# Transformer block with mixed token mixers and a gated feed-forward network

A Trainium2 kernel in Tile, and a series of changes to it. Each change is traced through the code, then its result is given.

The kernel normalises its input and projects it to delta-rule heads, linear-recurrence blocks and pooling groups, multiplies by the output weights, adds the residual, and runs a gated feed-forward network with a final norm. A product with a projection weight matrix is three PE matmuls over high and low float32r parts, which ScalarE and VectorE split into SBUF. `UpProjection` forms each of the 48 up-projection blocks from seven half-size products, one per slot. Functions deferred in `todo` run at the start of a later slot, and coroutines are polled on a modelled clock, which fixes where their instructions stand in the code. The framework sets all semaphores, and the `acc` tags of pool `ffn`, one slot each, pass from residuals to up-projection tiles to down-projection accumulators.

## The inputs

The reference program's inputs, by name, type and shape:

~~~text
x: float32 [1, 512, 2048]
norm1_w: float32 [1, 2048]
w_in: float32 [1, 2048, 5132]
pool_w: float32 [1, 4, 128, 128]
pool_b: float32 [1, 4, 128]
pool_scale: float32 [1, 512]
gdn_conv_w: float32 [1, 4, 2304]
gdn_a_log: float32 [1, 6]
gdn_dt_bias: float32 [1, 6]
gdn_norm_w: float32 [1, 128]
lru_conv_w: float32 [1, 4, 768]
lru_conv_b: float32 [1, 768]
lru_wa: float32 [1, 6, 128, 128]
lru_ba: float32 [1, 768]
lru_wx: float32 [1, 6, 128, 128]
lru_bx: float32 [1, 768]
lru_lambda: float32 [1, 768]
w_out: float32 [1, 2048, 2048]
norm2_w: float32 [1, 2048]
ffn_up: float32 [1, 2048, 12288]
ffn_conv_w: float32 [1, 3, 6144]
ffn_down: float32 [1, 6144, 2048]
final_norm_w: float32 [2048]
~~~

## The kernel

This version passes the check below. Parts that the changes do not touch are left out, as marked.

~~~python
from contextlib import ExitStack
import numpy as np
import concourse.bass as bass
import concourse.tile as tile
from concourse import mybir
F32 = mybir.dt.float32
F32R = mybir.dt.float32r
BF16 = mybir.dt.bfloat16
I32 = mybir.dt.int32
AF = mybir.ActivationFunctionType
ALU = mybir.AluOpType
AX = mybir.AxisListType
PSUM = bass.MemoryType.PSUM
DRAM = bass.MemoryType.DRAM
P = 128
S = 512
D = 2048
KT = D // P
NC = S // P
H = 6
NB = 6
NG = 4
WINS = (2, 4, 8, 16)
NFF = 48
EPS = 1e-6
NT = 11
NW = 4
_W = [("gcw", 72), ("lcw", 24), ("lcb", 6), ("lba", 6), ("lbx", 6), ("lam", 6), ("pb", 4), ("psc", 4),
      ("gnw", 1), ("fcw", 144), ("n2", 16), ("nf", 16)]
COL = {}
# ... lines 31 to 34 left out
NPRM = _o
U0, Q0, K0, V0, Z0, A0, XR0, GR0 = 0, 512, 1280, 2048, 2816, 3584, 3596, 4364
COL0 = {"u": U0, "q": Q0, "k": K0, "v": V0, "z": Z0, "xr": XR0, "gr": GR0}
ORDER = []
# ... lines 39 to 42 left out
UNITS = [(_k, _i, COL0[_k] + P * _i) for _k, _i in ORDER]
NU = len(UNITS)
KORDER = [0, 1, 2, 3] + [10 + i for i in range(6)] + [4 + i for i in range(6)]
HT, HK = S // 2, KT // 2
BLOCKS, SUMS = ["a11", "a12", "a22"], ["s3", "s1", "s2", "s4"]
DORD = [d + 8 * i for d in range(8) for i in range(2)]
G = 2
T_R, T_S, T_T = 0.216, 0.218, 0.109
INV_WAIT = 22.0
DOWN_GAP = 1.2
ND = 4
NWARM = 14
Y1, Y2, Y3 = 2.2, 2.8, 2.2
MANUAL = {mybir.EngineType.PE, mybir.EngineType.SP}
def bc(ap, n):
    return ap.unsqueeze(2).broadcast_to([ap.shape[0], ap.shape[1], n])
class Body:
    def __init__(self, tc, io):
        self.tc, self.nc, self.io = tc, tc.nc, io
        self.now, self.cos, self.polling = 0.0, [], False
    def spawn(self, gen):
        self.cos.append([self.now, gen])
        self.poll()
    def poll(self):
        if self.polling:
            return
        self.polling = True
        for co in list(self.cos):
            if co[0] <= self.now and co in self.cos:
                try:
                    d = next(co[1])
                    co[0] = self.now + d
                except StopIteration:
                    self.cos.remove(co)
        self.polling = False
    def step(self, dt):
        self.now += dt
        self.poll()
    def ensure(self, cond):
        while not cond():
            self.now = max(self.now, min(c[0] for c in self.cos))
            self.poll()
    def mm_s(self, out, lhsT, rhs):
        self.nc.tensor.matmul(out, lhsT, rhs, start=True, stop=True)
        self.now += T_S
    def tr_s(self, out, in_):
        self.nc.tensor.transpose(out, in_, self.ident)
        self.now += T_T
    def rsqrt(self, out, a, tag, n, iters=3):
        nc = self.nc
        y = self.sm.tile([P, n], F32, tag=f"rs_y{n}", name=f"{tag}_y", bufs=3)
        t = self.sm.tile([P, n], F32, tag=f"rs_t{n}", name=f"{tag}_t", bufs=3)
        nc.vector.tensor_scalar(t.bitcast(I32), a.bitcast(I32), 1, None, op0=ALU.logical_shift_right)
        nc.vector.tensor_scalar(y.bitcast(I32), t.bitcast(I32), -1, 0x5F3759DF, op0=ALU.mult, op1=ALU.add)
        for i in range(iters):
            nc.vector.scalar_tensor_tensor(out=t, in0=y, scalar=-0.5, in1=y, op0=ALU.mult, op1=ALU.mult)
            nc.vector.tensor_tensor(out=t, in0=t, in1=a, op=ALU.mult)
            nc.vector.scalar_tensor_tensor(out=out if i == iters - 1 else y, in0=t, scalar=1.5, in1=y,
                                           op0=ALU.add, op1=ALU.mult)
    def softplus(self, pool, out, x, n, tag, sign=1.0):
        nc = self.nc
        ab = pool.tile([P, n], F32, tag=f"{tag}a", name=f"{tag}_abs")
        u = pool.tile([P, n], F32, tag=f"{tag}u", name=f"{tag}_u")
        s = pool.tile([P, n], F32, tag=f"{tag}s", name=f"{tag}_s")
        z = pool.tile([P, n], F32, tag=f"{tag}z", name=f"{tag}_z")
# ... lines 108 to 121 left out
    def token_rstd(self, ssum, pool, tag, out):
        nc = self.nc
        n = ssum.shape[1] // P
        pt = self.aux.tile([P, S], F32, tag="aux", name=f"ps_{tag}")
        for c in range(n):
            nc.tensor.matmul(pt[:, c:c + 1], ssum[:, c * P:(c + 1) * P], self.ones[:, 0:1], start=True, stop=True)
            self.now += 0.43
        ms = pool.tile([P, n], F32, tag=f"ms{n}", name=f"ms_{tag}")
        nc.vector.tensor_scalar(ms, pt[:, 0:n], 1.0 / D, EPS, op0=ALU.mult, op1=ALU.add)
        rt = pool.tile([P, n], F32, tag=f"rt{n}", name=f"rt_{tag}")
        self.rsqrt(rt, ms, tag, n)
        yield 3.5
        ps = self.aux.tile([P, S], F32, tag="aux", name=f"{tag}_ps")
        for c in range(n):
            self.mm_s(ps[:, c * P:(c + 1) * P], rt[:, c:c + 1].broadcast_to([P, P]), self.ident)
        nc.scalar.copy(out=out, in_=ps[:, 0:n * P])
        self.rtok = rt
    def prep(self, src, name, pre="w"):
        nc = self.nc
        raw = self.wp.tile([P, 1024], F32, tag="raw", name=f"raw_{name}", bufs=3)
        nc.sync.dma_start(out=raw, in_=src)
        pool, n = (self.wp, NW) if pre == "w" else (self.wd, ND)
        hi = pool.tile([P, 1024], F32R, tag=pre + "hi", name=f"hi_{name}", bufs=n)
        lo = pool.tile([P, 1024], F32R, tag=pre + "lo", name=f"lo_{name}", bufs=n)
        nc.scalar.copy(out=hi, in_=raw)
        nc.vector.tensor_tensor(out=lo, in0=raw, in1=hi.bitcast(F32), op=ALU.subtract)
        return hi, lo
    def prep_half(self, src, i, name):
        return self.prep(src[:, 8 * i:8 * i + 8, :].rearrange("p k c -> p (k c)"), f"{name}_{i}")
    def prep_unit(self, src, name):
        return [self.prep_half(src, i, name) for i in range(2)]
    def mm3(self, ps, hi, lo, sl, a, b, start, stop):
        nc = self.nc
        nc.tensor.matmul(ps, hi[:, sl], a, start=start, stop=False)
        nc.tensor.matmul(ps, hi[:, sl], b, start=False, stop=False)
        nc.tensor.matmul(ps, lo[:, sl], a, start=False, stop=stop)
    def gemm(self, units, ah, al, before=None):
        for kt in range(KT):
            if before is not None:
                before(kt)
            sl = slice((kt % 8) * P, (kt % 8) * P + P)
            for ps, wts in units:
                hi, lo = wts[kt // 8]
                self.mm3(ps, hi, lo, sl, ah[kt], al[kt], kt == 0, kt == KT - 1)
                self.step(3 * T_R)
    def prm(self, name, i=0):
        return self.prmt[:, COL[name] + i:COL[name] + i + 1]
    def square_into(self, ssum, x, pool, d, tag, bufs, eng):
        nc = self.nc
        if d == 0:
            nc.scalar.activation(ssum, x, AF.Square)
            return
        sq = pool.tile([P, ssum.shape[1]], F32, tag=tag, name=f"sq{d}", bufs=bufs)
        nc.scalar.activation(sq, x, AF.Square)
        eng.tensor_tensor(out=ssum, in0=ssum, in1=sq, op=ALU.add)
    def split(self, x, n, name, scale=None):
        nc = self.nc
        h = self.ap_.tile([P, S], F32R, tag=f"ah{n}", name=f"{name}h{n}")
        l = self.ap_.tile([P, S], F32R, tag=f"al{n}", name=f"{name}l{n}")
        if scale is None:
            nc.scalar.copy(out=h, in_=x)
            nc.vector.tensor_tensor(out=l, in0=x, in1=h.bitcast(F32), op=ALU.subtract)
        else:
            nc.scalar.activation(h, x, AF.Copy, scale=scale)
            nc.vector.scalar_tensor_tensor(out=l, in0=x, scalar=scale, in1=h.bitcast(F32),
                                           op0=ALU.mult, op1=ALU.subtract)
        return h, l
    def run(self):
        tc, nc, io = self.tc, self.nc, self.io
        with ExitStack() as ctx:
            pool = lambda name, **k: ctx.enter_context(tc.tile_pool(name=name, **k))
# ... lines 193 to 200 left out
            self.prmt = cp.tile([P, NPRM], F32, name="prmt")
            cst = cp.tile([P, 4, P], F32, name="cst")
# ... lines 203 to 206 left out
    def psum(self, name):
        return self.mm.tile([P, S], F32, tag="mm", name=name)
    def auxt(self, name):
        return self.aux.tile([P, NC, P], F32, tag="aux", name=name)
    def tmp(self, name, shape=None, dt=F32):
        return self.tp.tile(shape or [P, S], dt, tag="t", name=name, bufs=NT)
    def parts(self, x, hi, lo):
        self.nc.scalar.copy(out=hi, in_=x)
        self.nc.vector.tensor_tensor(out=lo, in0=x, in1=hi.bitcast(F32), op=ALU.subtract)
    def in_phase(self):
        tc, nc, io = self.tc, self.nc, self.io
        with ExitStack() as ctx:
            pool = lambda name, **k: ctx.enter_context(tc.tile_pool(name=name, **k))
# ... lines 220 to 230 left out
            wab2 = [self.gp.tile([P, 8, P], F32R, tag=("LT", "T")[i], name=f"wab2_{i}", bufs=1) for i in range(2)]
# ... lines 232 to 236 left out
            n1 = g1.tile([P, KT], F32, name="n1")
# ... lines 238 to 281 left out
            self.rstd = g1.tile([P, S], F32, name="rstd1b")
            self.rcnt = g1.tile([P, NG, 16], F32, name="rcnt")
# ... lines 284 to 289 left out
            for n in range(2, NU):
# ... lines 291 to 297 left out
                if n == NU - 3:
                    for b in range(NB):
                        self.ensure(lambda: 10 + b in self.y)
                        t = self.gp.tile([P, S], F32, tag=("kbT", "qT")[b % 2], name=f"yr{b}", bufs=(4, 3)[b % 2])
# ... lines 302 to 306 left out
            def take(kt):
                for n in range(len(self.ah), min(KT, kt + 3)):
                    k = KORDER[n]
                    if n > kt and k not in self.y:
                        break
                    self.ensure(lambda: k in self.y)
                    h, l = self.split(self.y[k], n, "y")
                    self.ah.append(h)
                    self.al.append(l)
# ... lines 316 to 335 left out
    def evac(self, ps, name):
        x1 = self.tmp(f"x1_{name}")
        self.nc.vector.tensor_tensor(out=x1, in0=ps, in1=self.rstd, op=ALU.mult)
        return x1
    def conv(self, x1, out, wname, i, K, bias=None):
        nc = self.nc
        w = lambda k: self.prm(wname, i * K + k)
        if bias is None:
            nc.scalar.activation(out, x1, AF.Copy, scale=w(K - 1))
        else:
            nc.scalar.activation(out, x1, AF.Identity, bias=bias, scale=w(K - 1))
        for d in range(1, K):
            nc.vector.scalar_tensor_tensor(out=out[:, d:], in0=x1[:, :S - d], scalar=w(K - 1 - d), in1=out[:, d:],
                                           op0=ALU.mult, op1=ALU.add)
    def gdn_gates(self, ssum, psab):
        nc, g1, io = self.nc, self.g1, self.io
        n = NC * H
        sel = g1.tile([P, 12], F32, name="sel")
        nc.sync.dma_start(out=sel, in_=io["sel"])
        hb = g1.tile([P, 2, H], F32, name="hb")
# ... lines 356 to 361 left out
        pst = self.aux.tile([P, S], F32, tag="aux", name="ps_ab")
# ... lines 363 to 368 left out
        t3 = lambda nm: g1.tile([P, NC, H], F32, name=nm)
        f2 = lambda t: t.rearrange("p c h -> p (c h)")
        beta, g, x, ea = t3("beta"), t3("g"), t3("gx"), g1.tile([P, 1, H], F32, name="ea")
# ... lines 372 to 378 left out
        psg = self.aux.tile([P, S], F32, tag="aux", name="ps_g")
# ... lines 380 to 382 left out
        G = g1.tile([P, 2, NC, H], F32, name="G")
        nc.vector.tensor_copy(G.rearrange("p a c h -> p (a c h)"), psg[:, 0:2 * n])
        eG = g1.tile([P, 2, NC, H], F32, name="eG")
# ... lines 386 to 393 left out
    def wait(self, cond, d=0.7):
        while not cond():
            yield d
    def gdn_front(self, kind, h, ps):
# ... lines 398 to 407 left out
        else:
            yield from self.wait(lambda: has(h - 2, "at") if kind == "k" else has(h - 3, "o"))
            t = gp.tile([P, S], F32, tag=f"{kind}T", name=f"{kind}T{h}", bufs=3 if kind == "q" else 2)
        nc.scalar.activation(t, cv, AF.Silu)
        yield 12.0
        yield from self.wait(lambda: self.gates_ready)
        yield from self.wait(lambda: has(h - 4, "o") if kind == "k" else kind == "q" or has(h - 2, "o"))
        tok = self.auxt(f"tok_{kind}{h}")
        for c in range(NC):
            self.tr_s(tok[:, c, :], t[:, c * P:(c + 1) * P])
        if kind == "v":
            bv = gp.tile([P, NC, P], F32, tag="bv", name=f"bv{h}", bufs=2)
# ... lines 420 to 423 left out
        ss = gp.tile([P, NC], F32, tag=f"ss_{kind}", name=f"ss_{kind}{h}", bufs=2)
# ... lines 425 to 427 left out
        r = gp.tile([P, NC], F32, tag=f"r_{kind}", name=f"r_{kind}{h}", bufs=4)
        self.rsqrt(r, ss, f"r_{kind}{h}", NC)
        if kind == "q":
            nc.vector.tensor_scalar(r, r, float(P) ** -0.5, None, op0=ALU.mult)
            hd["rq"], hd["q"] = r, t
            yield from self.wait(lambda: "ft" in hd and has(h - 2, "o"))
            pa = self.auxt(f"ps_at{h}")
            for c in range(NC):
                self.mm_s(pa[:, c, :], hd["k"][:, c * P:(c + 1) * P], t[:, c * P:(c + 1) * P])
            at = gp.tile([P, NC, P], F32, tag="at", name=f"at{h}", bufs=2)
# ... lines 438 to 440 left out
        br = gp.tile([P, NC], F32, tag="br", name=f"br{h}", bufs=2)
# ... lines 442 to 444 left out
        dr = gp.tile([P, NC], F32, tag="dr", name=f"dr{h}", bufs=2)
        nc.vector.tensor_tensor(out=dr, in0=r, in1=self.eD[:, :, h], op=ALU.mult)
        kd = gp.tile([P, NC - 1, P], F32, tag="kd", name=f"kd{h}", bufs=4)
# ... lines 448 to 452 left out
        ft = gp.tile([P, NC, P], F32, tag="ft", name=f"ft{h}", bufs=2)
# ... lines 454 to 462 left out
        kbT = gp.tile([P, NC, P], F32, tag="kbT", name=f"kbT{h}", bufs=4)
# ... lines 464 to 467 left out
        if "LT" not in pr:
            pr["LT"] = gp.tile([P, 2 * NC, P], F32, tag="LT", name=f"LT{h // 2}", bufs=1)
# ... lines 470 to 474 left out
    def gdn_pair(self, p):
# ... lines 476 to 478 left out
        LT = self.pr[p]["LT"]
        d1 = self.dr.tile([4, 2 * NC, 32, 32], F32, tag="d1", name=f"d1_{p}", bufs=2)
# ... lines 481 to 483 left out
        ll = gp.tile([32, 32, 32], F32, tag="T", name=f"ll{p}", bufs=1)
        nc.gpsimd.dma_start(out=ll.rearrange("p s c -> p (s c)"), in_=d1.rearrange("b n s c -> (b n) (s c)"))
        tl = gp.tile([32, 32, 32], F32, tag="tl", name=f"tl{p}", bufs=1)
        nc.gpsimd.memset(tl, 0.0)
        nc.gpsimd.memset(tl.rearrange("p s c -> p (s c)")[:, 0:1024:33], 1.0)
        tm = gp.tile([32, 256], F32, tag="tm", name=f"tm{p}", bufs=1)
# ... lines 490 to 497 left out
        d2 = self.dr.tile([4, 2 * NC, 32, 32], F32, tag="d2", name=f"d2_{p}", bufs=2)
        nc.gpsimd.dma_start(out=d2.rearrange("b n s c -> (b n) (s c)"), in_=tl.rearrange("p s c -> p (s c)"))
        T = gp.tile([P, 2 * NC, P], F32, tag="T", name=f"T{p}", bufs=1)
# ... lines 501 to 506 left out
        TT = gp.tile([P, 2 * NC, P], F32, tag="TT", name=f"TT{p}", bufs=1)
# ... lines 508 to 513 left out
    def tri_inverse(self, h, LT, T, TT):
        nc = self.nc
        for lev in (32, 64):
# ... lines 517 to 519 left out
            X = self.tmp(f"X{h}_{lev}", [P, NC, P])
# ... lines 521 to 535 left out
    def gdn_scan(self, h):
# ... lines 537 to 541 left out
        mo = gp.tile([P, NC], F32, tag="mo", name=f"mo{h}", bufs=2)
        sq = self.tmp(f"sqo{h}", [P, NC, P])
        st = None
        small = lambda tag, nm: self.tp.tile([P, P], F32, tag=tag, name=nm, bufs=3 if tag == "st" else 2)
# ... lines 546 to 582 left out
        t = gp.tile([P, NC], F32, tag="mo2", name=f"mo2{h}", bufs=2)
# ... lines 584 to 586 left out
        fac = gp.tile([P, NC], F32, tag="fac", name=f"fac{h}", bufs=2)
# ... lines 588 to 594 left out
        yt = self.yp.tile([P, S], F32, name=f"y_gdn{h}")
        nc.scalar.activation(yt, pt.rearrange("p c d -> p (c d)"), AF.Copy, scale=self.prm("gnw"))
        hd["o"] = yt
    def z_gate(self, h, ps):
        nc, hd = self.nc, self.hd[h]
        x1 = self.evac(ps, f"z{h}")
        sz = self.tmp(f"sz{h}")
        nc.scalar.activation(sz, x1, AF.Silu)
        yield from self.wait(lambda: "o" in hd)
        nc.vector.tensor_tensor(out=hd["o"], in0=hd["o"], in1=sz, op=ALU.mult)
        self.y[4 + h] = hd["o"]
    def lru_consts(self):
        nc, g1 = self.nc, self.g1
        n = NB
        sp = g1.tile([P, n], F32, name="lsp")
        self.softplus(g1, sp, self.prmt[:, COL["lam"]:COL["lam"] + n], n, "spl", sign=-1.0)
        self.sc, self.nsc = g1.tile([P, n], F32, name="lsc"), g1.tile([P, n], F32, name="lnsc")
        nc.vector.tensor_scalar(self.sc, sp, -8.0, None, op0=ALU.mult)
        nc.vector.tensor_scalar(self.nsc, sp, 8.0, None, op0=ALU.mult)
    def lru_front(self, b, ps):
# ... lines 615 to 617 left out
        x1 = self.evac(ps, f"xr{b}")
        xc = self.tmp(f"xc{b}")
        self.conv(x1, xc, "lcw", b, 4, bias=self.prm("lcb", b))
        w2 = self.tmp(f"w2_{b}", [P, 2, 2 * P], F32R)
        self.parts(wl.rearrange("p a c -> p (a c)"), w2[:, 0, :], w2[:, 1, :])
        xh, xl = self.tmp(f"xch{b}", dt=F32R), self.tmp(f"xcl{b}", dt=F32R)
        self.parts(xc, xh, xl)
        yield 12.0
        gates = []
        for gi, bn in enumerate(("lba", "lbx")):
            pg = self.aux.tile([P, S], F32, tag="aux", name=f"ps_l{b}_{gi}")
# ... lines 629 to 631 left out
            nc.scalar.activation(t, pg, AF.Sigmoid, bias=self.prm(bn, b))
            gates.append(t)
        r, i = gates
        nc.gpsimd.tensor_tensor(out=i, in0=i, in1=xc, op=ALU.mult)
        a = self.tmp(f"la{b}")
        nc.scalar.activation(a, r, AF.Exp, scale=self.sc[:, b:b + 1])
        nc.scalar.activation(r, r, AF.Tanh, scale=self.nsc[:, b:b + 1])
        a2 = self.tmp(f"la2{b}")
        nc.gpsimd.tensor_tensor(out=a2, in0=a, in1=a, op=ALU.mult)
        nc.vector.scalar_tensor_tensor(out=a2, in0=a2, scalar=1.0, in1=r, op0=ALU.add, op1=ALU.mult)
        nc.scalar.activation(a2, a2, AF.Sqrt)
        nc.vector.memset(a2[:, 0:1], 1.0)
        nc.vector.tensor_tensor(out=i, in0=i, in1=a2, op=ALU.mult)
        hh = self.tmp(f"lh{b}")
        nc.vector.tensor_tensor_scan(out=hh, data0=a, data1=i, initial=0.0, op0=ALU.mult, op1=ALU.add)
        self.lh[b] = hh
    def lru_gate(self, b, ps):
        nc = self.nc
        x1 = self.evac(ps, f"gr{b}")
        nc.scalar.activation(x1, x1, AF.Gelu_apprx_tanh)
        yield from self.wait(lambda: b in self.lh)
        yl = self.tmp(f"yl{b}")
        nc.vector.tensor_tensor(out=yl, in0=self.lh[b], in1=x1, op=ALU.mult)
        y = self.dr.tile([P, S], F32, name=f"y_lru{b}")
        nc.gpsimd.dma_start(out=y, in_=yl)
        self.y[10 + b] = y
    def pool_mixer(self, g, ps):
# ... lines 659 to 673 left out
        w2 = self.tmp(f"wp2_{g}", [P, 2, P], F32R)
        self.parts(wp, w2[:, 0, :], w2[:, 1, :])
        dh, dl = self.tmp(f"pdh{g}", dt=F32R), self.tmp(f"pdl{g}", dt=F32R)
        self.parts(d, dh, dl)
        yield 9.0
        pp = self.aux.tile([P, S], F32, tag="aux", name=f"ps_p{g}")
        self.mm3(pp, w2[:, 0, :], w2[:, 1, :], slice(0, P), dh, dl, True, True)
        self.now += 3 * T_R
        y = self.gp.tile([P, S], F32, tag=("kT", "ft")[g % 2], name=f"y_pool{g}", bufs=2)
        nc.vector.tensor_scalar(y, pp, self.prm("pb", g), self.prm("psc", g), op0=ALU.add, op1=ALU.mult)
        self.y[g] = y
    def out_phase(self):
        tc, nc, io = self.tc, self.nc, self.io
        with ExitStack() as ctx:
            pool = lambda name, **k: ctx.enter_context(tc.tile_pool(name=name, **k))
            g2 = pool("g2", bufs=1)
            ep = self.ep = pool("ffn", bufs=1)
            xp = []
            for p in range(HK):
                t = ep.tile([P, 2, S], F32, tag=f"acc{2 * p}", name=f"xp{p}")
                nc.sync.dma_start(out=t, in_=io["xT"].rearrange("q (i k) s -> q k i s", i=2)[:, p])
                xp.append(t)
            res = lambda d: xp[d % HK][:, d // HK, :]
            x1d = self.dr.tile([P, KT, S], F32, name="x1d")
            ssum = g2.tile([P, S], F32, tag="ssum", name="ssum2")
            rstd = g2.tile([P, S], F32, tag="rstd", name="rstd2")
            self.forms = {f: [None] * HK for f in BLOCKS + SUMS}
            free = [f"{t}{n}" for n in range(KT) for t in ("ah", "al")]
            tt = nc.vector.tensor_tensor
            st = {}
            def act_tile(name, shape):
                return self.ap_.tile(shape, F32R, tag=free.pop(0), name=name)
            def sums(p):
                big = p == HK - 1
                xs = ep.tile([P, 2, S], F32, tag="acc12" if big else "r3", name=f"xs{p}")
                for i in range(2):
                    nc.scalar.activation(xs[:, i, :], res(p + 8 * i), AF.Copy, scale=self.prm("n2", p + 8 * i))
                t = st[p] = ep.tile([P, 4, HT], F32, tag="acc8" if big else "r1", name=f"st{p}", bufs=1 if big else 2)
                a11, a21, a12, a22 = xs[:, 0, 0:HT], xs[:, 0, HT:S], xs[:, 1, 0:HT], xs[:, 1, HT:S]
                tt(out=t[:, 1, :], in0=a21, in1=a22, op=ALU.subtract)
                tt(out=t[:, 2, :], in0=t[:, 1, :], in1=a11, op=ALU.subtract)
                tt(out=t[:, 3, :], in0=t[:, 2, :], in1=a12, op=ALU.add)
                tt(out=t[:, 0, :], in0=a11, in1=a21, op=ALU.subtract)
            def split_sums(p):
                t = st.pop(p)
                if p < HK - 2:
                    fh, fl = (ep.tile([P, 4, HT], F32R, tag=f"ea{2 * p + i}", name=f"fs{i}_{p}") for i in range(2))
                    nc.scalar.copy(out=fh, in_=t)
                    tt(out=fl, in0=t, in1=fh.bitcast(F32), op=ALU.subtract)
                    for i, f in enumerate(SUMS):
                        self.forms[f][p] = fh[:, i, :], fl[:, i, :]
                    return
                for n in range(2):
                    fh, fl = (act_tile(f"fs{i}_{p}_{n}", [P, 2, HT]) for i in range(2))
                    nc.scalar.copy(out=fh, in_=t[:, 2 * n:2 * n + 2, :])
                    tt(out=fl, in0=t[:, 2 * n:2 * n + 2, :], in1=fh.bitcast(F32), op=ALU.subtract)
                    for i in range(2):
                        self.forms[SUMS[2 * n + i]][p] = fh[:, i, :], fl[:, i, :]
            def split_block(x, h, l, d):
                nc.scalar.activation(h, x, AF.Copy, scale=self.prm("n2", d))
                nc.vector.scalar_tensor_tensor(out=l, in0=x, scalar=self.prm("n2", d), in1=h.bitcast(F32),
                                               op0=ALU.mult, op1=ALU.subtract)
            def first_block(p):
                t = act_tile(f"fa_{p}", [P, 2, HT])
                split_block(res(p)[:, 0:HT], t[:, 0, :], t[:, 1, :], p)
                self.forms["a11"][p] = t[:, 0, :], t[:, 1, :]
            def second_blocks(p):
                h, l = (act_tile(f"fb{i}_{p}", [P, S]) for i in range(2))
                split_block(res(p + 8), h, l, p + 8)
                self.forms["a12"][p] = h[:, 0:HT], l[:, 0:HT]
                self.forms["a22"][p] = h[:, HT:S], l[:, HT:S]
            def out_done(d, ps):
                tt(out=res(d), in0=res(d), in1=ps, op=ALU.add)
                nc.gpsimd.dma_start(out=x1d[:, d, :], in_=res(d))
            def squares(d, eng, tag="r1", bufs=2):
                if d == 0:
                    nc.scalar.activation(ssum, res(d), AF.Square)
                    return
                sq = ep.tile([P, S], F32, tag=tag, name=f"sq{d}", bufs=bufs)
                nc.scalar.activation(sq, res(d), AF.Square)
                eng.tensor_tensor(out=ssum, in0=ssum, in1=sq, op=ALU.add)
            def finished(n, ps):
                d = DORD[n]
                out_done(d, ps)
                squares(d, nc.gpsimd)
                if d >= HK:
                    sums(d - HK)
                    if d - HK < HK - 2:
                        split_sums(d - HK)
            def norm2():
                yield 5.0
                yield from self.token_rstd(ssum, g2, "n2", rstd)
            for n in range(2):
                finished(n, self.first_out[n])
            wts = self.out_w
            wts += [[] for _ in range(KT - len(wts))]
            half = lambda n, i: wts[n].append(self.prep_half(io["w_out"][DORD[n]], i, f"o{n}"))
            for n in range(2, KT - 2):
                ps = self.psum(f"ps_o{n}")
                self.gemm([(ps, wts[n])], self.ah, self.al)
                if n + 2 < KT - 2:
                    half(n + 2, 0)
                    half(n + 2, 1)
                elif n + 2 == KT - 2:
                    half(KT - 2, 0)
                    half(KT - 1, 0)
                else:
                    half(KT - 2, 1)
                    half(KT - 1, 1)
# ... lines 783 to 787 left out
            def during(kt):
# ... lines 789 to 794 left out
                p = {4: 0, 5: 1, 7: 2, 8: 3, 10: 4, 11: 5, 13: 6}.get(kt)
                if p is not None:
                    first_block(p)
                    second_blocks(p)
                if kt in (9, 12):
                    up.split(1 if kt == 9 else 2)
            last = [self.psum(f"ps_o{n}") for n in (KT - 2, KT - 1)]
            self.gemm([(last[i], wts[KT - 2 + i]) for i in range(2)], self.ah, self.al, before=during)
            for i in range(2):
                out_done(DORD[KT - 2 + i], last[i])
            first_block(HK - 1)
            up.split(3)
            sums(HK - 1)
            split_sums(HK - 1)
            second_blocks(HK - 1)
            def last_squares():
                for i in range(2):
                    squares(DORD[KT - 2 + i], nc.vector, ("acc10", "acc2")[i], 1)
                self.spawn(norm2())
            up.todo[1] = [last_squares]
            NS = len(up.slots)
            acc, acc2 = [None] * KT, [None] * (KT // 2)
            gh, gl, wd, graw = {}, {}, {}, {}
            chunks = [(0, 1), (0, 0)] + [(j0, i) for j0 in range(G, NFF, G) for i in range(2)]
            first = [12, 13, 14, 15, 8, 9, 10, 11, 6, 7, 0, 1, 2, 3, 4, 5]
            def acc_load(d):
                t = acc2[d // 2] = ep.tile([P, 2, S], F32, tag=f"acc{d}", name=f"accd{d}")
                nc.sync.dma_start(out=t, in_=x1d[:, d:d + 2, :])
                acc[d:d + 2] = t[:, 0, :], t[:, 1, :]
            def g_load(j0):
                graw[j0] = ep.tile([P, G, S], F32, tag="r3", name=f"graw{j0}")
                for i in range(G):
                    nc.sync.dma_start(out=graw[j0][:, i, :], in_=up.gd[j0 + i])
            def g_split(j):
                j0, i = j // G * G, j % G
                odd = j0 // G % 2
                t = ep.tile([P, 2, S], F32R, tag=("r1", f"ea{i}")[odd], name=f"gs{j}", bufs=(2, 1)[odd])
                self.parts(graw[j0][:, i, :], t[:, 0, :], t[:, 1, :])
                gh[j], gl[j] = t[:, 0, :], t[:, 1, :]
            raws = {}
            def w_load(c):
                j0, i = chunks[c]
                for k in range(G):
                    t = raws[c, k] = self.wp.tile([P, 1024], F32, tag="raw", name=f"raw_d{c}_{k}", bufs=3)
                    nc.sync.dma_start(out=t, in_=io["w_down"][j0 + k][:, 1024 * i:1024 * i + 1024])
            def w_split(c, k):
                hi, lo = (self.wp.tile([P, 1024], F32R, tag=t, name=f"{t}_d{c}_{k}", bufs=NW) for t in ("whi", "wlo"))
                self.parts(raws.pop((c, k)), hi, lo)
                wd.setdefault(c, []).append((hi, lo))
            for k, fn in ((25, lambda: acc_load(12)), (24, lambda: acc_load(14)), (9, lambda: w_load(0)),
                          (6, lambda: g_load(0)), (5, lambda: acc_load(6)), (3, lambda: w_split(0, 0)),
                          (3, lambda: acc_load(8)), (2, lambda: g_split(0)), (2, lambda: w_split(0, 1)),
                          (1, lambda: g_split(1)), (1, lambda: w_load(1)), (0, lambda: acc_load(10))):
                up.todo.setdefault(NS - k, []).append(fn)
            for e, d in ((1, 0), (3, 2), (4, 4)):
                up.todo.setdefault(NS + e, []).append(lambda d=d: acc_load(d))
            for i in range(NS):
                up.slot(i)
            self.ensure(lambda: not self.cos)
            n = 0
            for c, (j0, half) in enumerate(chunks[:-2]):
                ds = first[8 * (c % 2):8 * (c % 2) + 8] if c < 2 else range(8 * half, 8 * half + 8)
                for i, d in enumerate(ds):
                    if n % 2 == 0 and c < 2:
                        up.slot(NS + n // 2)
                    n += 1
                    if i == 0 and c > 0:
                        w_load(c + 1)
                    if i == 1 and c % 2 == 0:
                        g_load(j0 + G)
# ... lines 865 to 869 left out
                    ps = pl.tile([P, S], F32, tag=tag, name=f"ps_d{j0}_{d}")
                    wsl = slice((d % 8) * P, (d % 8) * P + P)
                    for k in range(G):
                        hi, lo = wd[c][k]
                        self.mm3(ps, hi, lo, wsl, gh[j0 + k], gl[j0 + k], k == 0, k == G - 1)
                    self.step(3 * G * T_R)
                    nc.vector.tensor_tensor(out=acc[d], in0=acc[d], in1=ps, op=ALU.add)
            c = len(chunks) - 1
            w_load(c)
            for k in range(G):
                w_split(c, k)
            j0 = NFF - G
            wl = [wd[c - 1], wd[c]]
            HS = S // 2
            NP, ND_ = (2, 6), 10
            s3 = g2.tile([P, 2, HS], F32, tag="ssum", name="ssum3")
            r3 = g2.tile([P, 2, HS], F32, tag="rstd", name="rstd3")
            pts, norm_row = {}, {}
            AFTER = 9
            def sums(t, parts, last=False):
                first = t not in pts
                if first:
                    pts[t] = self.mm.tile([P, S], F32, tag="mm", name=f"ps_n3_{t}")
                for i, q in enumerate(parts):
                    for c in range(HS // P):
                        nc.tensor.matmul(pts[t][:, c:c + 1], q[:, c * P:(c + 1) * P], self.ones[:, 0:1],
                                         start=first and i == 0 and c == 0, stop=last and i == len(parts) - 1,
                                         skip_group_check=True)
                        self.now += 0.21
            def finish(t, late):
                sl = slice(t * HS, (t + 1) * HS)
                for d in range(ND_, KT):
                    nc.scalar.activation(acc[d][:, sl], acc[d][:, sl], AF.Copy, scale=self.prm("nf", d))
                yield 4.0 if t == 0 else 0.5
                n = HS // P
                sums(t, late[-2:] + [s3[:, t, :]], last=True)
                pt = pts[t]
                ms = g2.tile([P, n], F32, tag=f"ms{n}", name=f"ms3_{t}", bufs=2)
                nc.vector.tensor_scalar(ms, pt[:, 0:n], 1.0 / D, EPS, op0=ALU.mult, op1=ALU.add)
                rt = g2.tile([P, n], F32, tag=f"rt{n}", name=f"rt3_{t}", bufs=2)
                self.rsqrt(rt, ms, f"n3_{t}", n)
                yield 3.0
                ps = self.aux.tile([P, S], F32, tag="aux", name=f"n3_ps{t}")
# ... lines 913 to 916 left out
            def scale(t, e):
                sl = slice(t * HS, (t + 1) * HS)
                a = acc[e][:, sl]
                if e < ND_:
                    nc.vector.scalar_tensor_tensor(out=a, in0=a, scalar=self.prm("nf", e), in1=norm_row[t][:, 0:HS],
                                                   op0=ALU.mult, op1=ALU.mult)
                else:
                    nc.gpsimd.tensor_tensor(out=a, in0=a, in1=r3[:, t, :], op=ALU.mult)
                if e % 2:
                    nc.sync.dma_start(out=io["outT"][:, e - 1:e + 1, sl], in_=acc2[e // 2][:, :, sl])
            for t in range(2):
                sl = slice(t * HS, (t + 1) * HS)
                late, ps8, n8 = [], {}, 8 if t == 0 else 0
                def part(d, i):
                    hi, lo = wl[d // 8][i]
                    wsl = slice((d % 8) * P, (d % 8) * P + P)
                    self.mm3(ps8[d][:, :HS], hi, lo, wsl, gh[j0 + i][:, sl], gl[j0 + i][:, sl], i == 0, i == G - 1)
                    self.step(3 * T_R * HS / S)
                def parts(ds):
                    for d in ds:
                        pl, tag = (self.mm, "mm") if d % 2 else (self.aux, "aux")
                        ps8[d] = pl.tile([P, S], F32, tag=tag, name=f"ps_e{t}_{d}")
                        part(d, 0)
                    for d in ds:
                        for i in range(1, G):
                            part(d, i)
                        a = acc[d][:, sl]
                        nc.vector.tensor_tensor(out=a, in0=a, in1=ps8[d][:, :HS], op=ALU.add)
                        q = self.ap_.tile([P, HS], F32, tag=("ah", "al")[t] + str(d), name=f"sq3_{t}_{d}")
                        if d == 0:
                            nc.scalar.activation(s3[:, t, :], a, AF.Square)
                            continue
                        nc.scalar.activation(q, a, AF.Square)
                        if d < KT - NP[t]:
                            nc.gpsimd.tensor_tensor(out=s3[:, t, :], in0=s3[:, t, :], in1=q, op=ALU.add)
                        else:
                            late.append(q)
                            if len(late) > 2:
                                sums(t, late[-3:-2])
                        if t == 1 and d > AFTER:
                            self.ensure(lambda: 0 in norm_row)
                            scale(0, d - AFTER - 1)
                            if d - AFTER - 1 + ND_ < KT:
                                scale(0, d - AFTER - 1 + ND_)
                if n8:
                    parts(range(n8))
                for d in range(n8, KT):
                    parts([d])
                if t == 1:
                    for e in range(KT - AFTER - 1, ND_):
                        scale(0, e)
                self.spawn(finish(t, late))
            self.ensure(lambda: not self.cos)
            for e in (0, 1, 10, 2, 3, 11, 4, 5, 12, 6, 7, 13, 8, 9, 14, 15):
                scale(1, e)
class UpProjection:
    SLOT = {"b11": 0, "t1": 3, "b22": 4, "b21": 5, "t2": 6, "t3": 8, "t4": 9}
    ACT_FORM = {"b22": "s4", "b11": "a11", "t3": "s3", "t1": "s1", "t2": "s2", "b21": "a12", "t4": "a22"}
    CHAIN = {"b11": ("ra", (0, 0)), "t1": ("ra", (1, 0)), "t2": ("ra", (1, 1)), "t4": ("ra", (0, 1)),
             "b22": ("rb", (1, 1)), "t3": ("rb", (1, 0)), "b21": ("rc", (0, 1))}
    NEXT = {"b11": "t1", "t1": "t2", "t2": "t4", "b22": "t3"}
    TAG = {"ra": ("raw", 3), "rb": ("r1", 2), "rc": ("r3", 1)}
    BANK = {"b22": "z", "t1": "z", "b11": "x", "b21": "x", "t2": "y", "t3": "y", "t4": "y"}
    LAG, LEAD = 3, 7
    def __init__(self, body, ep, rstd):
        self.b, self.nc, self.ep, self.rstd = body, body.nc, ep, rstd
        self.slots = sorted(((1 if (j, f) == (1, "b11") else 7 * j + o, j, f)
                             for j in range(NFF) for f, o in self.SLOT.items()))
        self.raw, self.parts, self.bank, self.st = {}, {}, {}, {}
        self.todo, self.gd = {}, {}
        self.n_load = self.n_split = 0
    def block(self, j, f):
        g, i = self.CHAIN[f][1]
        return self.b.io["w_up"][j, g][:, 8 * i:8 * i + 8, :].rearrange("p k c -> p (k c)")
    def load(self, n):
        while self.n_load < min(n, len(self.slots)):
            _, j, f = self.slots[self.n_load]
            self.n_load += 1
            if f in ("b22", "b11", "b21"):
                r = self.CHAIN[f][0]
                tag, bufs = self.TAG[r]
                pool = self.b.wp if tag == "raw" else self.ep
                t = pool.tile([P, 1024], F32, tag=tag, name=f"{r}{j}", bufs=bufs)
                self.nc.sync.dma_start(out=t, in_=self.block(j, f))
                self.raw[j, r] = t
    def split(self, n):
        nc, wp = self.nc, self.b.wp
        while self.n_split < min(n, len(self.slots)):
# ... lines 1005 to 1007 left out
            hi = wp.tile([P, 1024], F32R, tag="whi", name=f"hi_{f}_{j}", bufs=NW)
            lo = wp.tile([P, 1024], F32R, tag="wlo", name=f"lo_{f}_{j}", bufs=NW)
# ... lines 1010 to 1014 left out
    def product(self, j, f):
# ... lines 1016 to 1018 left out
        if first:
            pool, tag = (b.aux, "aux") if k == "z" else (b.mm, "mm")
            self.bank[j, k] = pool.tile([P, S], F32, tag=tag, name=f"ps_{k}{j}")
        ps = self.bank[j, k][:, 0:HT]
        hi, lo = self.parts.pop((j, f))
        for kt in range(HK):
            sl = slice(kt * P, kt * P + P)
            ta, tb = b.forms[self.ACT_FORM[f]][kt]
            st, en = first and kt == 0, kt == HK - 1
            mm = lambda w, x, s, e: nc.tensor.matmul(ps, w[:, sl], x, start=s, stop=e, skip_group_check=True)
            mm(hi, ta, st, False)
            mm(hi, tb, False, False)
            mm(lo, ta, False, en)
        b.step(8 * 0.36)
    def stage(self, j, f):
        nc, ep, b = self.nc, self.ep, self.b
        x, y, z = (self.bank.get((j, k)) for k in "xyz")
        ps = lambda t: t[:, 0:HT]
        tt = nc.vector.tensor_tensor
        at = lambda d, fn: self.todo.setdefault(self.now + d, []).append(fn)
        if f == "b11":
            e = ep.tile([P, 4, HT], F32, tag=f"acc{6 * (1 - j % 2)}", name=f"e{j}")
            self.st[j] = {"p1": e[:, 0, :], "z1": e[:, 1, :], "v": e[:, 2, :], "u3": e[:, 3, :]}
            nc.scalar.copy(out=e[:, 0, :], in_=ps(x))
            return
        s = self.st[j]
        if f == "t1":
            nc.scalar.copy(out=s["z1"], in_=ps(z))
        elif f == "b21":
            s["gv"] = ep.tile([P, 2, S], F32, tag=f"acc{4 + 6 * (1 - j % 2)}", name=f"gv{j}")
            nc.scalar.copy(out=s["gv"][:, 0, 0:HT], in_=ps(x))
        elif f == "t2":
            tt(out=s["v"], in0=s["p1"], in1=ps(y), op=ALU.add)
            tt(out=s["gv"][:, 1, 0:HT], in0=ps(z), in1=s["v"], op=ALU.subtract)
        elif f == "t3":
            gv = s["gv"]
            tt(out=s["u3"], in0=s["p1"], in1=ps(y), op=ALU.add)
            tt(out=gv[:, 1, HT:S], in0=s["z1"], in1=s["u3"], op=ALU.subtract)
            at(1, lambda: tt(out=gv[:, 1, :], in0=gv[:, 1, :], in1=self.rstd, op=ALU.mult))
        elif f == "t4":
            gv = s["gv"]
            tt(out=gv[:, 0, HT:S], in0=s["p1"], in1=ps(y), op=ALU.add)
            h = ep.tile([P, 2, S], F32, tag=f"acc{2 + 6 * (1 - j % 2)}", name=f"h{j}")
            def conv():
                tt(out=h[:, 0, :], in0=gv[:, 0, :], in1=self.rstd, op=ALU.mult)
                b.conv(h[:, 0, :], h[:, 1, :], "fcw", j, 3)
            def gelu():
                nc.scalar.activation(h[:, 1, :], h[:, 1, :], AF.Gelu_apprx_tanh)
            def mul():
                tt(out=gv[:, 1, :], in0=gv[:, 1, :], in1=h[:, 1, :], op=ALU.mult)
                self.gd[j] = b.dr.tile([P, S], F32, name=f"g{j}")
            at(1, conv)
            at(2, gelu)
            at(3, mul)
            at(4, lambda: nc.sync.dma_start(out=self.gd[j], in_=gv[:, 1, :]))
            del self.st[j]
    def slot(self, now):
        self.now = now
        self.load(now + self.LEAD + 1)
        self.split(now + self.LAG + 1)
        for fn in self.todo.pop(now, []):
            fn()
        if now < len(self.slots):
            _, j, f = self.slots[now]
            self.product(j, f)
            self.stage(j, f)
# ... lines 1085 to 1120 left out
def kernel(**inputs):
# ... lines 1122 to 1125 left out
    for name, v in _layout(inputs).items():
        arrays[f"in_{name}"] = v
        io[name] = nc.dram_tensor(f"in_{name}", v.shape, mybir.dt.from_np(v.dtype), kind="ExternalInput").ap()
    io["outT"] = nc.dram_tensor("outT", (P, KT, S), F32, kind="ExternalOutput").ap()
# ... lines 1130 to 1135 left out
~~~

## The check

Each version is built for the chip and then run in the instruction-level simulator with its race detector on. The run must end, and the outputs must be finite and agree with the reference within bounds. A version can fail by a data race (a PSUM bank conflict among them), a semaphore race, a deadlock, NaN or inf, wrong values, a read of memory that it has not written, or a refusal by the build. The simulator fills memory that was never written with NaN and refuses most reads of bytes that still belong to an earlier tile. Tile gives a tile its slot at its first write; tiles of one tag take their slots in the order in which the code first writes them, while other ready work may be reordered; a deadlock over slots is found when the kernel is built.

## Change 1, to the kernel above

~~~diff
--- before.py
+++ after.py
@@ -809,7 +809,7 @@
             second_blocks(HK - 1)
             def last_squares():
                 for i in range(2):
-                    squares(DORD[KT - 2 + i], nc.vector, ("acc10", "acc2")[i], 1)
+                    squares(DORD[KT - 2 + i], nc.vector, ("acc10", "acc6")[i], 1)
                 self.spawn(norm2())
             up.todo[1] = [last_squares]
             NS = len(up.slots)
~~~

The second of the two tiles that `last_squares` squares into moves from tag `acc2` to tag `acc6`, where `e0` also lives. Two things are to be checked: whether `e0` can reach its last read in stage `t4` without depending on the PE matmuls that `norm2` issues from `ssum`, and whether later tiles of `acc6` are first written only after that square is summed.

Slot 0's stage `b11` writes `e0` on `acc6`. `up.todo[1] = [last_squares]` runs in slot 1, so the square of block 15 comes second on a tag with one slot. It needs `e0` released, and `e0` is last read by `in0=s["p1"]` in stage `t4`, slot 7 for `j` = 0. `norm2` is spawned in slot 1 and yields 5.0. Each product steps 8 * 0.36 = 2.88, so its matmuls on `ssum` are issued after slot 2's product, at 5.76, ahead of slots 3 to 7.

`MANUAL` names PE, and the Trainium skill ("TensorE: Matmul & The Clock Gate") states that matmuls start and complete in program order. The circle closes: the square waits for `e0`; `e0` waits for the product `(0, "t4")`; that product stands behind the `ssum` matmuls; those wait for the square to be added to `ssum`.

The second place is in order: `e2` is written in slot 12 and `acc_load(6)` runs at `NS - 5`, both behind the square in the code. Neither is reached.

Verdict: it deadlocks.

Result: the version deadlocked.

~~~text
DeadlockException: Deadlock detected!
Tile sq15_6465 (needed by I-6466, InstActivation from kernel.py::753) is waiting for a slot of tag 'acc6' of pool 'ffn' (bufs=1); all of that tag's slots are held by e0_6456.
Tile rb2_6746 (needed by I-6747, InstDMACopy from kernel.py::1000) is waiting for a slot of tag 'r1' of pool 'ffn' (bufs=2); all of that tag's slots are held by rb0_6253, rb1_6495.
If the tiles on a line above must be live at the same time, raise bufs= for their tag or give some of them another tag.
  line 1130, in kernel: with tile.TileContext(nc, schedule_with_timeline_sim=True) as tc:
~~~

## Change 2, to the kernel above

~~~diff
--- before.py
+++ after.py
@@ -637,7 +637,7 @@
         nc.scalar.activation(a, r, AF.Exp, scale=self.sc[:, b:b + 1])
         nc.scalar.activation(r, r, AF.Tanh, scale=self.nsc[:, b:b + 1])
         a2 = self.tmp(f"la2{b}")
-        nc.gpsimd.tensor_tensor(out=a2, in0=a, in1=a, op=ALU.mult)
+        nc.scalar.activation(a2, a, AF.Square)
         nc.vector.scalar_tensor_tensor(out=a2, in0=a2, scalar=1.0, in1=r, op0=ALU.add, op1=ALU.mult)
         nc.scalar.activation(a2, a2, AF.Sqrt)
         nc.vector.memset(a2[:, 0:1], 1.0)
@@ -700,7 +700,7 @@
             self.forms = {f: [None] * HK for f in BLOCKS + SUMS}
             free = [f"{t}{n}" for n in range(KT) for t in ("ah", "al")]
             tt = nc.vector.tensor_tensor
-            st = {}
+            st, first_tags = {}, []
             def act_tile(name, shape):
                 return self.ap_.tile(shape, F32R, tag=free.pop(0), name=name)
             def sums(p):
@@ -734,6 +734,7 @@
                 nc.vector.scalar_tensor_tensor(out=l, in0=x, scalar=self.prm("n2", d), in1=h.bitcast(F32),
                                                op0=ALU.mult, op1=ALU.subtract)
             def first_block(p):
+                first_tags.append(free[0])
                 t = act_tile(f"fa_{p}", [P, 2, HT])
                 split_block(res(p)[:, 0:HT], t[:, 0, :], t[:, 1, :], p)
                 self.forms["a11"][p] = t[:, 0, :], t[:, 1, :]
@@ -761,7 +762,7 @@
                     if d - HK < HK - 2:
                         split_sums(d - HK)
             def norm2():
-                yield 5.0
+                yield 12.0
                 yield from self.token_rstd(ssum, g2, "n2", rstd)
             for n in range(2):
                 finished(n, self.first_out[n])
@@ -825,12 +826,12 @@
                 graw[j0] = ep.tile([P, G, S], F32, tag="r3", name=f"graw{j0}")
                 for i in range(G):
                     nc.sync.dma_start(out=graw[j0][:, i, :], in_=up.gd[j0 + i])
+            g_tags = [[first_tags[4 * q + 2 * i:4 * q + 2 * i + 2] for i in range(G)] for q in range(2)]
             def g_split(j):
                 j0, i = j // G * G, j % G
-                odd = j0 // G % 2
-                t = ep.tile([P, 2, S], F32R, tag=("r1", f"ea{i}")[odd], name=f"gs{j}", bufs=(2, 1)[odd])
-                self.parts(graw[j0][:, i, :], t[:, 0, :], t[:, 1, :])
-                gh[j], gl[j] = t[:, 0, :], t[:, 1, :]
+                h, l = (self.ap_.tile([P, S], F32R, tag=t, name=f"g{k}{j}") for k, t in zip("hl", g_tags[j0 // G % 2][i]))
+                self.parts(graw[j0][:, i, :], h, l)
+                gh[j], gl[j] = h, l
             raws = {}
             def w_load(c):
                 j0, i = chunks[c]
@@ -841,9 +842,9 @@
                 hi, lo = (self.wp.tile([P, 1024], F32R, tag=t, name=f"{t}_d{c}_{k}", bufs=NW) for t in ("whi", "wlo"))
                 self.parts(raws.pop((c, k)), hi, lo)
                 wd.setdefault(c, []).append((hi, lo))
-            for k, fn in ((25, lambda: acc_load(12)), (24, lambda: acc_load(14)), (9, lambda: w_load(0)),
-                          (6, lambda: g_load(0)), (5, lambda: acc_load(6)), (3, lambda: w_split(0, 0)),
-                          (3, lambda: acc_load(8)), (2, lambda: g_split(0)), (2, lambda: w_split(0, 1)),
+            for k, fn in ((25, lambda: acc_load(12)), (24, lambda: acc_load(14)), (8, lambda: w_load(0)),
+                          (5, lambda: g_load(0)), (5, lambda: acc_load(6)), (3, lambda: w_split(0, 0)),
+                          (2, lambda: acc_load(8)), (2, lambda: g_split(0)), (2, lambda: w_split(0, 1)),
                           (1, lambda: g_split(1)), (1, lambda: w_load(1)), (0, lambda: acc_load(10))):
                 up.todo.setdefault(NS - k, []).append(fn)
             for e, d in ((1, 0), (3, 2), (4, 4)):
@@ -884,7 +885,7 @@
             NP, ND_ = (2, 6), 10
             s3 = g2.tile([P, 2, HS], F32, tag="ssum", name="ssum3")
             r3 = g2.tile([P, 2, HS], F32, tag="rstd", name="rstd3")
-            pts, norm_row = {}, {}
+            pts, norm_row, sq4 = {}, {}, {}
             AFTER = 9
             def sums(t, parts, last=False):
                 first = t not in pts
@@ -942,7 +943,10 @@
                             part(d, i)
                         a = acc[d][:, sl]
                         nc.vector.tensor_tensor(out=a, in0=a, in1=ps8[d][:, :HS], op=ALU.add)
-                        q = self.ap_.tile([P, HS], F32, tag=("ah", "al")[t] + str(d), name=f"sq3_{t}_{d}")
+                        if d % 4 == 0:
+                            q4 = ep.tile([P, 4, HS], F32, tag=f"ea{4 * t + d // 4}", name=f"sq3_{t}_{d}")
+                            sq4[t] = q4
+                        q = sq4[t][:, d % 4, :]
                         if d == 0:
                             nc.scalar.activation(s3[:, t, :], a, AF.Square)
                             continue
@@ -970,7 +974,8 @@
             for e in (0, 1, 10, 2, 3, 11, 4, 5, 12, 6, 7, 13, 8, 9, 14, 15):
                 scale(1, e)
 class UpProjection:
-    SLOT = {"b11": 0, "t1": 3, "b22": 4, "b21": 5, "t2": 6, "t3": 8, "t4": 9}
+    SLOT = {"b11": 0, "t1": 4, "b22": 6, "t2": 8, "b21": 9, "t3": 10, "t4": 12}
+    START = {(1, "b11"): 1, (0, "b21"): 5, (1, "t1"): 9, (1, "b22"): 11}
     ACT_FORM = {"b22": "s4", "b11": "a11", "t3": "s3", "t1": "s1", "t2": "s2", "b21": "a12", "t4": "a22"}
     CHAIN = {"b11": ("ra", (0, 0)), "t1": ("ra", (1, 0)), "t2": ("ra", (1, 1)), "t4": ("ra", (0, 1)),
              "b22": ("rb", (1, 1)), "t3": ("rb", (1, 0)), "b21": ("rc", (0, 1))}
@@ -980,7 +985,7 @@
     LAG, LEAD = 3, 7
     def __init__(self, body, ep, rstd):
         self.b, self.nc, self.ep, self.rstd = body, body.nc, ep, rstd
-        self.slots = sorted(((1 if (j, f) == (1, "b11") else 7 * j + o, j, f)
+        self.slots = sorted(((self.START.get((j, f), 7 * j + o), j, f)
                              for j in range(NFF) for f, o in self.SLOT.items()))
         self.raw, self.parts, self.bank, self.st = {}, {}, {}, {}
         self.todo, self.gd = {}, {}
@@ -1042,10 +1047,11 @@
             nc.scalar.copy(out=e[:, 0, :], in_=ps(x))
             return
         s = self.st[j]
+        if f in ("b21", "t2") and "gv" not in s:
+            s["gv"] = ep.tile([P, 2, S], F32, tag=f"acc{4 + 6 * (1 - j % 2)}", name=f"gv{j}")
         if f == "t1":
             nc.scalar.copy(out=s["z1"], in_=ps(z))
         elif f == "b21":
-            s["gv"] = ep.tile([P, 2, S], F32, tag=f"acc{4 + 6 * (1 - j % 2)}", name=f"gv{j}")
             nc.scalar.copy(out=s["gv"][:, 0, 0:HT], in_=ps(x))
         elif f == "t2":
             tt(out=s["v"], in0=s["p1"], in1=ps(y), op=ALU.add)
~~~

The up-projection slots are reordered, `norm2` starts later, `g_split` moves to the `first_tags` tags, final squares move to `ea` tags, and one LRU square moves to ScalarE. Two things are to be checked: whether `rstd2` is written, in code order, before the first deferred `t3` multiply reads it, and whether the `fa_` tiles have had their last `b11` read when `g_split` reuses their tags.

`last_squares` spawns `norm2` in slot 1, and each product steps 8 * 0.36 = 2.88. The wait of 12.0 ends after five products, at 14.40 in slot 5. `token_rstd` issues four sums at 0.43, reaches 16.12 and yields 3.5, to 19.62. Slot 6 ends at 19.00 and slot 7 at 21.88, so `nc.scalar.copy(out=out, in_=ps[:, 0:n * P])` writes `rstd2` inside slot 7's product. Sorted with `START`, `(0, "t3")` is slot 7, and its `at(1, ...)` multiply runs in slot 8, behind that write.

`first_block` records eight tags, and `free.pop(0)` hands each out once. The `fa_` tiles are `forms["a11"]`, last read by `b11` products. `(47, "b11")` has key 329; eleven keys remain from there, so its index is 325. `g_split(0)` and `g_split(1)` run at 334 and 335, after that last read.

The final squares leave the `ah` and `al` tags for `ea0` to `ea7`, whose forms are last read by `(47, "t3")` in slot 334. The `acc` tags keep their order too: `e{j}` is last read under key 7j + 12, before `b11` of `j` + 2 at key 7j + 14. For `j` = 46, `t4` is slot 330, before `acc_load(6)` at 331; `mul` runs at 333, before `acc_load(8)` at 334; and the store runs at 334, before `acc_load(10)` at 336. `rc47` is split in slot 330, before `g_load(0)` takes `r3` at 331.

Verdict: it passes the check.

Result: the version passed the check.

## Change 3, to the kernel above

~~~diff
--- before.py
+++ after.py
@@ -1037,7 +1037,7 @@
         tt = nc.vector.tensor_tensor
         at = lambda d, fn: self.todo.setdefault(self.now + d, []).append(fn)
         if f == "b11":
-            e = ep.tile([P, 4, HT], F32, tag=f"acc{6 * (1 - j % 2)}", name=f"e{j}")
+            e = ep.tile([P, 4, HT], F32, tag=f"acc{2 * (j % 2)}", name=f"e{j}")
             self.st[j] = {"p1": e[:, 0, :], "z1": e[:, 1, :], "v": e[:, 2, :], "u3": e[:, 3, :]}
             nc.scalar.copy(out=e[:, 0, :], in_=ps(x))
             return
~~~

The tile `e{j}` of the up-projection moves from tags `acc6` and `acc0` to `acc0` and `acc2`, for even and odd `j`. Two things are to be checked: whether the square from `last_squares`, then `e{j}`, `h{j}` and `e{j+2}` can follow one another on `acc2` without a cycle of waits, and whether `acc_load(0)` and `acc_load(2)` come after the last up-projection tiles on their tags.

Slot 1 runs `last_squares` from `todo` before its product and stage, so the square of block 15 is written on `acc2` before `e1`. That square is released by VectorE's `eng.tensor_tensor(out=ssum, in0=ssum, in1=sq, op=ALU.add)`, which needs only earlier squares and nothing of `e1`. For odd `j` below 47, `t4`, the last read of `e{j}`, is slot 7j + 7. `conv` first writes `h{j}` at 7j + 8, `mul` last reads it at 7j + 10, and `b11` of `j` + 2 is 7j + 12: slots 14, 15, 17 and 19 for `j` = 1. Each first write stands after the last read of the tile before it, and `conv`, `gelu` and `mul` need no product later than `t4` of `j`. No cycle of waits forms.

On `acc0` only even `e{j}` follow one another. `e46` is last read in slot 329, before `acc_load(0)` at `NS` + 1 = 337. On `acc2`, `e47` is last read in slot 335 and `h47` by `mul` at 338, before `acc_load(2)` at 339.

Verdict: it passes the check.

Result: the version passed the check.

## Change 4, to the kernel above

~~~diff
--- before.py
+++ after.py
@@ -1045,7 +1045,7 @@
         if f == "t1":
             nc.scalar.copy(out=s["z1"], in_=ps(z))
         elif f == "b21":
-            s["gv"] = ep.tile([P, 2, S], F32, tag=f"acc{4 + 6 * (1 - j % 2)}", name=f"gv{j}")
+            s["gv"] = ep.tile([P, 2, S], F32, tag=f"acc{4 + 2 * (j % 2)}", name=f"gv{j}")
             nc.scalar.copy(out=s["gv"][:, 0, 0:HT], in_=ps(x))
         elif f == "t2":
             tt(out=s["v"], in0=s["p1"], in1=ps(y), op=ALU.add)
~~~

The tile `gv{j}` moves from tags `acc10` and `acc4` to `acc4` and `acc6`, for even and odd `j`, so odd ones share `acc6` with even `e{j}`. Two things are to be checked: whether `e2` can wait on `acc6` for `gv1` without holding up work that `gv1` needs, and whether `gv47` is first written on `acc6` before `acc_load(6)` takes that tag.

First writes on `acc6`, which has one slot, stand in the order `e0` (slot 0), `gv1` (slot 10, `b21`), `e2` (slot 12, `b11` of `j` = 2). `e0` is last read in slot 7, so `gv1` gets the slot. `gv1` is last read by its store, `at(4, ...)` after `t4` in slot 14: slot 18.

The first write of `e2` is `nc.scalar.copy(out=e[:, 0, :], in_=ps(x))`. Behind it on ScalarE stand the first term of `conv` (slot 15) and `gelu` (slot 16) for `j` = 1, which need the product of slot 14. The `tc.manual_schedule` in `out_phase` names Activation, so ScalarE keeps this written order, and the Trainium skill ("PSUM — Partial Sum Buffer") calls its queue strict FIFO. The circle closes: `e2` waits for the store of `gv1`, the store for `mul`, `mul` for `conv` and `gelu`, and those for the copy into `e2`.

The second place is a second fault. `acc_load(6)` takes `acc6` in slot 331, `gv47` is first written in slot 332, and the accumulator is kept until outputs that need block 47. Slot 12 stops the build first.

Verdict: it deadlocks.

Result: the version deadlocked.

~~~text
DeadlockException: Deadlock detected!
Tile rc3_7007 (needed by I-7008, InstDMACopy from kernel.py::1000) is waiting for a slot of tag 'r3' of pool 'ffn' (bufs=1); all of that tag's slots are held by rc2_6778.
Tile e2_6876 (needed by I-6877, InstTensorCopy from kernel.py::1042) is waiting for a slot of tag 'acc6' of pool 'ffn' (bufs=1); all of that tag's slots are held by gv1_6810.
If the tiles on a line above must be live at the same time, raise bufs= for their tag or give some of them another tag.
  line 1130, in kernel: with tile.TileContext(nc, schedule_with_timeline_sim=True) as tc:
~~~

## Change 5, to the kernel above

~~~diff
--- before.py
+++ after.py
@@ -1058,7 +1058,7 @@
         elif f == "t4":
             gv = s["gv"]
             tt(out=gv[:, 0, HT:S], in0=s["p1"], in1=ps(y), op=ALU.add)
-            h = ep.tile([P, 2, S], F32, tag=f"acc{2 + 6 * (1 - j % 2)}", name=f"h{j}")
+            h = ep.tile([P, 2, S], F32, tag=f"acc{8 + 2 * (j % 2)}", name=f"h{j}")
             def conv():
                 tt(out=h[:, 0, :], in0=gv[:, 0, :], in1=self.rstd, op=ALU.mult)
                 b.conv(h[:, 0, :], h[:, 1, :], "fcw", j, 3)
~~~

The tile `h{j}` keeps tag `acc8` for even `j` and moves from `acc2` to `acc10` for odd `j`, a tag that even `gv{j}` also uses. Two things are to be checked: whether `conv` first writes `h47` before `acc_load(10)` takes `acc10` at slot `NS`, and whether `mul` has its last read of `h{j}` before `gv{j+1}` needs that slot.

`(47, "t4")` is slot `NS` - 1 = 335, so `at(1, conv)` appends `conv` to `todo[336]`. The entry `(0, lambda: acc_load(10))` was appended to `todo[NS]`, the same list, before the loop `for i in range(NS)` began. `for fn in self.todo.pop(now, [])` runs them in that order, so `accd10` is first written on `acc10` and `h47` comes second, on a tag with one slot.

`accd10` holds `acc[10]` and `acc[11]`, last read by the output DMA in `scale`. Before that, the last chunk must add products of `gh[47]`, which `g_split` makes from `graw[46]`, loaded from `up.gd[47]`. That block is stored from `gv[:, 1, :]` after `mul` has read `h47`. The circle closes: `h47` waits for `accd10`, `accd10` for the output, the output for block 47, and block 47 for `h47`.

The second place holds: for odd `j` below 47, `mul` runs in the `todo` of slot 7j + 10, and `gv{j+1}` is first written by that slot's stage, which follows.

Verdict: it deadlocks.

Result: the version deadlocked.

~~~text
DeadlockException: Deadlock detected!
Tile h47_17452 (needed by I-17455, InstTensorTensor from kernel.py::1063) is waiting for a slot of tag 'acc10' of pool 'ffn' (bufs=1); all of that tag's slots are held by accd10_17453.
If the tiles on a line above must be live at the same time, raise bufs= for their tag or give some of them another tag.
  line 1130, in kernel: with tile.TileContext(nc, schedule_with_timeline_sim=True) as tc:
~~~
